# A change to a kernel

A Trainium2 kernel in raw Bass. Each change is traced through the code before it is run; then its result is given, and at the end why.

## The inputs

From the reference program:

~~~python
D_MODEL = 2048
BATCH = 1
SEQ = 256
DEPTH = 1
D_MIX = D_MODEL
HG_DK = 128
HG_DV = 128
HG_WIDTH = D_MIX // 2
HG_HEADS = HG_WIDTH // HG_DV
HG_QK = HG_HEADS * HG_DK
GDN_DK = 128
GDN_DV = 128
GDN_WIDTH = D_MIX - HG_WIDTH
GDN_HEADS = GDN_WIDTH // GDN_DV
GDN_QK = GDN_HEADS * GDN_DK
CONV_K = 4
CHUNK = 64
D_FF = 4 * D_MODEL
N_MOD = 6
EPS = 1e-6
HG_COLS = 2 * HG_QK + 2 * HG_WIDTH
GDN_CONV_CH = 2 * GDN_QK + GDN_WIDTH
GDN_COLS = GDN_CONV_CH + GDN_WIDTH + 2 * GDN_HEADS
IN_COLS = HG_COLS + GDN_COLS
MEM_LEN = 256
HEAD_DIM = 64
A_WIDTH = 3 * D_MODEL // 8
A_HEADS = A_WIDTH // HEAD_DIM
A_PATTERNS = ((128, 1), (512, 4), (2048, 16))
B_WIDTH = D_MODEL // 4
B_HEADS = B_WIDTH // HEAD_DIM
BLOCK_Q = 128
C_HEADS = 4
C_VW = 3 * D_MODEL // 8
C_DV = C_VW // C_HEADS
C_DK = C_DV // 2
C_KW = C_HEADS * C_DK
C_GATE_RANK = 16
C_GATE_TAU = 16.0
C_CHUNK = 64
MIX_WIDTH = A_WIDTH + B_WIDTH + C_VW
PROJ_WIDTH = sum(PROJ_SPLITS)
CROSS_HEADS = 4
CROSS_DH = 128
CONV_W = 3
def setup_inputs(seed=0):
    out = dict(first_inputs(seed))
    for name, value in second_inputs(seed + 1).items():
        if name != "x":
            out[name + "_2"] = value
    return out
def setup_inputs(seed=0):
    import zlib
    import numpy as np
    out = dict(_drawn_inputs(seed))
    spreads = {}
    factors = {'post_mix_norm': 2.737,
     'pre_ffn_norm': 2.821,
     'post_ffn_norm': 2.968,
     'hg_norm': 3.543,
     'gdn_norm': 4.416,
     'mem_norm_2': 7.797,
     'f_bias_2': 64.0,
     'c_gate_b_2': 4.271,
     'c_norm_2': 3.324,
     'norm_cross_2': 8.0,
     'conv_b_2': 36.177,
     'norm_ffn_2': 8.0}
    for name, (base, spread) in spreads.items():
        noise = np.random.default_rng([zlib.crc32(name.encode()), seed]).standard_normal(out[name].shape)
        drawn = base * np.exp(spread * noise) if base else spread * noise
        out[name] = __import__('jax').numpy.asarray(drawn.astype(out[name].dtype))
    for name, factor in factors.items():
        out[name] = (out[name] * factor).astype(out[name].dtype)
    return out
~~~

## The kernel

This version passes the check below. Parts that the changes do not touch are left out, as marked.

~~~python
import numpy as np
import concourse.bass as bass
from concourse import mybir
from contextlib import ExitStack
F32 = mybir.dt.float32
F32R = mybir.dt.float32r
U8 = mybir.dt.uint8
ALU = mybir.AluOpType
ACT = mybir.ActivationFunctionType
AX = mybir.AxisListType.X
ds = bass.ds
D, T = 2048, 256
KT = D // 128
TT = T // 128
# ... lines 15 to 19 left out
EPS = 1e-6
# ... lines 21 to 25 left out
XH, XD = 4, 128
DFF2 = 5504
UW = 1024
RAWN, SPN = 4, 4
# ... lines 30 to 35 left out
class Chunk:
    def __init__(self, w, row0, col0, kn, width, lhs, out, row_step=0, col_step=0, ada=None, phase=None, mid=0, pair=False,
                 fill=(), turned=None):
        self.w, self.row0, self.col0, self.kn, self.width = w, row0, col0, kn, width
        self.lhs, self.out, self.row_step, self.col_step = lhs, out, row_step, col_step
        self.ada, self.phase, self.mid = ada, phase, mid
        self.tiles = None
# ... lines 43 to 49 stand in the diff
    def ada_after(self, j):
        return self.mid * (j == 1) if self.mid else int(bool(self.ada) and j in self.ada)
    def load_of(self, j):
# ... lines 53 to 55 left out
def number(segments, first_loads, mod_sums, first_out):
    u, n, done, signals = 0, len(first_loads), [1] * 4, [1] * 4
# ... lines 58 to 61 left out
    for iters, chunks in segments:
        for i in range(iters):
            for c in chunks:
# ... lines 65 to 80 left out
                now["end"] = dict(u=u, done=list(done), banks=c.banks, width=c.width, half=c.half, out=c.out,
                                  col=c.out[2] + i * c.out[3])
# ... lines 83 to 99 left out
    tail.at = dict(u=u, n=n, ada=ada, done=list(done), signals=list(signals), prev=prev["end"])
# ... lines 101 to 117 left out
    count = (d <= 128).astype(int) + (d % 4 == 0) + (d % 16 == 0)
# ... lines 119 to 126 left out
def block_pair(nc, a, out, stop=None):
    with ExitStack() as ctx:
        sems = {}
        def S(name):
            if name not in sems:
                sems[name] = ctx.enter_context(nc.semaphore(name))
            return sems[name]
        def psb(name, shape, dt=F32):
# ... lines 135 to 142 left out
        MOD = psb("modulation", [128, 4, D])
        CF = psb("tables", [128, 6, 128])
        CM = psb("masks", [128, NMASK, 128], U8)
        COLS = psb("columns", [128, 384])
        ROWS = psb("small_rows", [128, 496])
        GATES = psb("gates", [128, 10, 16])
        SM = psb("small", [128, 256])
# ... lines 150 to 158 left out
        LH, LL, P = region(*LT, ("proj", [128, TT, INC], F32))
# ... lines 160 to 164 left out
        LH2, LL2, X, Y, L2H, L2L, NAT, VEC = region(
# ... lines 166 to 176 left out
        PS = ctx.enter_context(nc.psum_tensor("banks", [128, 8, 512], F32))
# ... lines 178 to 190 left out
        def ck(name, row0, col0, kn, width, lhs, outp, **kw):
            return Chunk(a[name], row0, col0, kn, width, lhs, outp, **kw)
        first = (LH, LL)
        second = (LH2, LL2)
        hid = (L2H, L2L)
        def whole(name, out_kind, tensor, cols, lhs=second, kn=KT, hooks0=None):
            chunks = []
            for c0 in range(0, cols, UW):
                w = min(UW, cols - c0)
                chunks.append(ck(name, 0, c0, kn, w, lhs, (out_kind, tensor, c0, 0), phase=hooks0 if c0 == 0 else None))
            return chunks
        def in1(j, phase=None, ada=None, col0=0):
# ... lines 203 to 205 left out
        def down1(c, step=0, phase=None, ada=(None, None), lhs=hid, second_half="none"):
            return [ck("w_ff2", c * UW, h * UW, 8, UW, lhs, ("add", Y, h * UW, 0), row_step=step * UW,
                       phase=phase if h == 0 else second_half, ada=ada[h]) for h in range(2)]
        MODF = MOD[:, :, :].rearrange("p c d -> p (c d)")
        NATG, NATV = MOD[:, 0, :].rearrange("p (t n) -> p t n", t=TT), MOD[:, 1, :].rearrange("p (t n) -> p t n", t=TT)
# ... lines 211 to 218 stand in the diff
            return [ck("w_down_2", c * UW, h * UW, kn, UW, lhs, ("add", X, h * UW, 0), row_step=step * UW,
                       phase=phase if h == 0 else second_half) for h in range(2)]
        MEM_KV = MOD[:, 2, :]
# ... lines 222 to 233 left out
        stages = {
            "mix1": [(1, whole("w_out", "post", Y, D, hooks0="mix1"))],
            "ffn1": [(1, [up1(0, phase="norm_ffn1", ada=mod_loads(6, 4, 3, 5, 6, 7))]), (1, [up1(1, phase="hid1_first", ada=mod_loads(7, 0, 0, 1, 2, 3))]),
                     (6, down1(0, 1, "hid_wait") + [up1(2, 1, "hid1")]),
                     (1, down1(6, phase="hid_wait", ada=(mod_loads(7, 4, 1, 3), mod_loads(7, 6, 1, 3)), second_half="hid1_tail")),
                     (1, down1(7, phase="hid1_last", lhs=second))],
            "in2": [(1, whole("w_in_2", "copy", P2, INC2 - 8, hooks0="norm_in2"))],
            "mix2": [(1, [ck("w_out_2", r0, h * UW, kn, UW, (P2R, P2R), ("add", X, h * UW, 0), phase=ph if h == 0 else None)
# ... lines 242 to 248 stand in the diff
                           (1, down2(3, phase="hid_wait") + up2(5, 0, ("hid2", None))),
                           (1, down2(4, phase="hid_wait", second_half="hid2_tail")),
                           (1, down2(5, phase="hid2_last", lhs=second))]
# ... lines 252 to 254 left out
        for c in (stages["mix1"][0][1][-1], stages["ffn1"][-1][1][-1], stages["mix2"][0][1][-1], stages["co"][0][1][-1],
                  stages["ffn2"][-1][1][-1]):
            c.staggered = True
# ... lines 258 to 263 stand in the diff
        stages["mix1"][0][1][0].fill = KEY_FILL
        stages["ffn1"][0][1][0].fill = VALUE_FILL[0]
# ... lines 266 to 274 left out
        for name, part in stages.items():
# ... lines 276 to 283 left out
        RELEASE, TAIL = number(segs, FIRST_LOADS, DVE_SUMS, ("copy", P, 4 * UW, 0))
        round_of, r = {}, 0
# ... lines 286 to 290 left out
        def sp_chunk(sp, c, i):
            n = c.at["n"]
            def load(dst, src, whole=True):
                nonlocal n
                if n >= RAWN:
                    kind, value = RELEASE[n - RAWN]
# ... lines 297 to 356 left out
        def dve_chunk(dve, c, i, hooks, evac):
            for k in range(c.kn):
# ... lines 359 to 362 left out
                dve.tensor_tensor(WLO[:, u % SPN, 0:c.width], raw_unit(c, n, k),
                                  WHI[:, u % SPN, 0:c.width].bitcast(F32), ALU.subtract).then_inc(S("low_made"), 1)
                if c.ada and k % 2 == 1 and k // 2 in c.ada:
                    half_row, pair = c.ada[k // 2]
                    acc = MODF[:, half_row * UW:half_row * UW + UW]
                    m = n + 1
                    dve.wait_ge(S(f"weights_in{m % RAWN}"), landed(m))
# ... lines 370 to 376 stand in the diff
            if done is not None:
                dve.wait_ge(S("ada_used"), done)
            dve.scalar_tensor_tensor(out=acc, in0=row, scalar=COLS[:, 112 + kt:113 + kt], in1=acc,
                                     op0=ALU.mult, op1=ALU.add).then_inc(S("ada_used"), 1)
        def pe_chunk(pe, c, i, hooks):
# ... lines 382 to 428 left out
            for k in range(c.kn):
                hooks(c, k, i)
                pe.wait_ge(S("low_made"), val(c.at["u"] + k + 1, c.du, i))
                for h, w in halves if k < by_unit else ():
# ... lines 433 to 438 stand in the diff
        def out_banks(c, i, kinds):
            p = c.at["prev"]
# ... lines 441 to 443 left out
            for b in range(p["banks"]):
                h, t = divmod(b, 2)
                count = val(p["done"][b], c.ddone[b], i)
                last = b == p["banks"] - 1 and p["u"] is not None
                unit = val(p["u"], c.du, i) if last else None
                yield (b, t, h, min(p["half"], p["width"] - p["half"] * h), count, (S("unit_used"), unit) if last else
                       (S(f"bank_done{b}"), DONE_BUT_LAST(c, b, i)), val(p["col"], q["col"] - p["col"], i))
        def DONE_BUT_LAST(c, b, i):
# ... lines 452 to 458 stand in the diff
                    dst, lo = dst[h], col
# ... lines 460 to 467 stand in the diff
                act_square(act, "post_mix", b + 4 * (col // UW), PS[:, b, 0:w], PARTS["post_mix"][:, t, col // 512 + h:col // 512 + h + 1])
        def dve_evac(dve, c, i):
            for b, t, h, w, count, (sem, value), col in out_banks(c, i, ("post",)):
                dve.wait_ge(sem, value)
                dve.wait_ge(S("squares_summed"), SQUARES_BEFORE["post_mix"] + b + 4 * (col // UW) + 1)
                dve.tensor_tensor(Y[:, t, col + 512 * h:col + 512 * h + w], PS[:, b, 0:w],
                                  MOD[:, 0, col + 512 * h:col + 512 * h + w], ALU.mult).then_inc(S(f"bank_free{b}"), 1)
            for b, t, h, w, count, (sem, value), col in out_banks(c, i, ("add",)):
                dve.wait_ge(sem, value)
                o = c.at["prev"]["out"][1][:, t, col + 512 * h:col + 512 * h + w]
                dve.tensor_tensor(o, o, PS[:, b, 0:w], ALU.add).then_inc(S(f"bank_free{b}"), 1)
# ... lines 479 to 485 left out
        def pe_round(pe, r, rows, kt0, nk, i=None, step=0, f0=0):
# ... lines 487 to 494 left out
        def act_round(act, r, lh, kt0, nk, i=None, step=0):
# ... lines 496 to 499 left out
        def dve_round(dve, r, lh, ll, kt0, nk, nhigh, i=None, step=0, hstep=0):
# ... lines 501 to 505 left out
        def pe_split(pe, name, rows, nk=KT, ready=None, first=0, wait=True):
            if ready:
                pe.wait_ge(*ready)
            r0 = round_of[name]
            for j in range(first, first + nk, 2):
                pe_round(pe, r0 + j // 2, rows, j, 2)
            if wait:
                pe.wait_ge(S("round_free"), r0 + (first + nk) // 2)
# ... lines 514 to 518 left out
        def pair_waits(name, *steps):
            def wait(k):
                return lambda pe: pe.wait_ge(S("round_free"), round_of[name] + k + 1)
            fns = [wait(k) for k in range(KT // 2)]
            for k, f in steps:
                fns[k] = both(f, fns[k])
            return fns
        def tile_waits(name, *steps):
            def wait(k):
                def f(pe):
                    pe.wait_ge(S("round_free"), round_of[name] + k // 2 + 1)
                return f
            fns = [wait(k) if k % 2 == 0 else None for k in range(KT)]
            for k, f in steps:
                fns[k] = both(f, fns[k]) if fns[k] else f
            return fns
        def act_split(act, name, lh, nk=KT, first=0):
            for j in range(first, first + nk, 2):
                act_round(act, round_of[name] + j // 2, lh, j, 2)
        def dve_split(dve, name, lh, ll, nk=KT, first=0):
            for j in range(first, first + nk, 2):
                dve_round(dve, round_of[name] + j // 2, lh, ll, j, 2, nhigh_of[name] + j // 2 + 1)
        class Chain:
            n = 0
            def __init__(self, eng):
                self.eng = eng
            def __call__(self, ins):
                Chain.n += 1
                ins.then_inc(S("vector_step"), 1)
                self.eng.wait_ge(S("vector_step"), Chain.n)
        NORMS = ["norm_in", "mem", "hg_heads", "gdn_heads", "post_mix", "pre_ffn", "post_ffn", "mix_in", "gla_heads",
# ... lines 550 to 552 left out
        SQUARES = dict(post_mix=8, pre_ffn=4, post_ffn=6, mix_in=4, cross_in=6, ffn2_in=6, final=6)
        PARTS = {n: SM[:, c0:c0 + TT * m].rearrange("p (t j) -> p t j", t=TT) for n, c0, m in (
            ("post_mix", 64, 4), ("pre_ffn", 72, 2), ("post_ffn", 76, 3), ("mix_in", 82, 2), ("cross_in", 86, 3), ("ffn2_in", 64, 3), ("final", 70, 3))}
        def before(counts):
            return {n: sum(counts(x) for x in NORMS[:m]) for m, n in enumerate(NORMS)}
# ... lines 558 to 569 stand in the diff
                for b in (t, 2 + t):
                    act.wait_ge(S(f"bank_free{b}"), c.at["done"][b])
                act_square(act, name, t, rows[:, t, 0:UW], PARTS[name][:, t, 0:1])
        def act_squares_last_half(act, name, rows, done):
            for b in range(4):
                h, t = divmod(b, 2)
                act.wait_ge(S(f"bank_free{b}"), done[b])
                act_square(act, name, TT + b, rows[:, t, UW + 512 * h:UW + 512 * h + 512], PARTS[name][:, t, 1 + h:2 + h])
# ... lines 578 to 582 left out
        def dve_rstd(dve, name, t=None, stat=None, n=D):
            if stat is None:
                dve.wait_ge(S("squares_summed"), SQUARES_BEFORE[name] + t + 1)
                stat = rstd(name, t)
            dve.tensor_scalar(stat, stat, 1.0 / n, EPS, ALU.mult, ALU.add).then_inc(S("mean_ready"), 1)
            dve.wait_ge(S("rstd_ready"), MEANS_BEFORE[name] + (t or 0) + 1)
        def dve_rstd_joint(dve, link, name):
            m = NORMS.index(name)
            stat = SM[:, 2 * m:2 * m + TT]
            dve.wait_ge(S("squares_summed"), SQUARES_BEFORE[name] + SQUARES[name])
            link(dve.tensor_reduce(stat, PARTS[name], AX, ALU.add))
            dve.tensor_scalar(stat, stat, 1.0 / D, EPS, ALU.mult, ALU.add).then_inc(S("mean_ready"), 1)
            dve.wait_ge(S("rstd_ready"), MEANS_BEFORE[name] + 1)
        def dve_rstd_pieces(dve, link, name, t):
            part, stat = PARTS[name], rstd(name, t)
            dve.wait_ge(S("squares_summed"), SQUARES_BEFORE[name] + 2 * t + 2)
            link(dve.tensor_tensor(stat, part[:, t, 0:1], part[:, t, 1:2], ALU.add))
            dve.tensor_scalar(stat, stat, 1.0 / D, EPS, ALU.mult, ALU.add).then_inc(S("mean_ready"), 1)
            dve.wait_ge(S("rstd_ready"), MEANS_BEFORE[name] + t + 1)
        def pool_rstd(pool, name, stat=None):
# ... lines 603 to 606 left out
                nc.gpsimd.tensor_tensor(x, x, MINUS_HALF[:, 0:x.shape[1]], ALU.pow).then_inc(S("rstd_ready"), 1)
# ... lines 608 to 611 left out
        MEM_GAIN = COLS[:, 240:256]
        GAIN0, BIAS0, BIAS1 = COLS[:, 224:240], COLS[:, 352:368], COLS[:, 368:384]
        SHIFT_COL, SCALE_COL = GATES[:, 1, :], GATES[:, 0, :]
# ... lines 615 to 672 left out
            def f(act):
                act.wait_ge(S("mem_in"), 16)
                act.activation(MEM_SPARE, MEM_ROWS[:, t, :], ACT.Square, accum_out=rstd("mem", t)).then_inc(
                    S("squares_summed"), 1)
                act.wait_ge(S("squares_summed"), SQUARES_BEFORE["mem"] + t + 1)
            return f
        def act_memory_scale(t):
            def f(act):
                act.wait_ge(S("rstd_ready"), MEANS_BEFORE["mem"] + t + 1)
                act.activation(MEM_ROWS[:, t, :], MEM_ROWS[:, t, :], ACT.Copy, scale=rstd("mem", t)).then_inc(
                    S("rows_scaled"), 1)
# ... lines 684 to 688 left out
                dve.tensor_scalar(stat, stat, 1.0 / D, EPS, ALU.mult, ALU.add).then_inc(S("mean_ready"), 1)
        def pe_memory_turn(j):
            def f(pe):
                if j == 0:
                    pe.wait_ge(S("rows_scaled"), 2 * TT)
                    pe.wait_ge(S("round_free"), round_of["mem"])
                pe_round(pe, round_of["mem"] + j, MEM_ROWS, 2 * j, 2)
            return f
        def act_memory_turn(j):
            def f(act):
                r = round_of["mem"] + j
                act.wait_ge(S("round_ready"), r + 1)
                for k in range(2):
                    last = act.activation(MEM_TURNED[:, 2 * j + k, :], PS[:, 4 + r % 4, T * k:T * k + T], ACT.Copy,
                                          scale=MEM_GAIN[:, 2 * j + k:2 * j + k + 1])
                last.then_inc(S("round_free"), 1)
# ... lines 705 to 1006 left out
                    dve.tensor_tensor(k, k, self.halves(self.kT, t, m)[0], ALU.mult).then_inc(self.s("keys"), 1)
# ... lines 1008 to 1060 left out
                dve.tensor_tensor(self.qm[:, 1, :], self.qm[:, 1, :], self.qT[:, 1, :], ALU.mult).then_inc(self.s("keys"), 1)
# ... lines 1062 to 1070 left out
                dve.tensor_scalar(stat, stat, 1.0 / dv, EPS, ALU.mult, ALU.add).then_inc(S("mean_ready"), 1)
# ... lines 1072 to 1085 left out
        def cols(x, c0, n=GRP):
# ... lines 1087 to 1096 left out
        def bank_cols(b0, nb):
            return PS[:, b0:b0 + nb, :].rearrange("p b n -> p (b n)")
# ... lines 1099 to 1157 left out
            def f(act):
                if n == 1 and j == 0:
                    act.wait_ge(S("round_free"), CONVS)
                c0 = (4 + n) * GRP
                last = act.activation(P[:, j, c0:c0 + GRP], P[:, j, c0:c0 + GRP], ACT.Silu)
                if j == 1:
                    last.then_inc(S("conv_silu"), 1)
            return f
        def act_qk_square(n, sq, done):
            def f(act):
                act.wait_ge(S("conv_silu"), done)
                act.activation(QK_SQUARES[sq], (G0, G1)[n], ACT.Square).then_inc(S("qk_squared"), 1)
# ... lines 1170 to 1178 left out
            def f(pe):
                pe.wait_ge(S("qk_squared"), n + 1)
                for e in range(16):
                    t, h = divmod(e, H1)
                    mm = nc.tensor.matmul(PS[:, 4 + 2 * n, e:e + 1], of_head(QK_SQUARES[n], h, 128 * t, 128), ONES[:, 0:1], start=True,
                                          stop=True)
                mm.then_inc(S("norms_summed"), 1)
# ... lines 1186 to 1404 left out
            def f(dve):
                dve.wait_ge(S("norm_roots"), 1)
                dve.wait_ge(S("v_turned"), 1)
                dve.tensor_tensor(heads3(RHS, t), slots(t).rearrange("p (h n) -> p h n", h=H1), by_head(6, t),
                                  ALU.mult).then_inc(S("rhs_made"), 1)
# ... lines 1410 to 1594 left out
        def dve_norm_piece(dve, link, name, c0, c1, w, shift=None):
# ... lines 1596 to 1605 left out
        def pool_norm_ffn1(pool):
# ... lines 1607 to 1611 left out
            pool.dma_start(MEM_HERE[:, :, :].rearrange("p k t -> p (k t)"), a["memory_turned"]).then_inc(S("mem_in"), 16)
            pool.dma_start(X[:, :, :], a["x"].rearrange("(t p) d -> p t d", p=128)).then_inc(S("x2_in"), 16)
# ... lines 1614 to 1617 left out
        def pe_mod_sum(pe, row, steps):
            pe.wait_ge(S("ada_used"), steps)
            if row:
                pe.wait_ge(S("mod_copied"), row)
            else:
                pe.wait_ge(S("round_free"), round_of["mix1"] + 8)
# ... lines 1624 to 1651 stand in the diff
            def dve_first(dve):
                link = Chain(dve)
                residual(dve, link)
# ... lines 1655 to 1657 left out
            def dve_rows(dve):
                dve_norm_piece(dve, Chain(dve), NORM_OF[name], UW, D, w, shift)
            def dve_second(dve):
# ... lines 1661 to 1674 stand in the diff
            pe_mod_sum(pe, 2, ADA_IN + KT)
        def pe_mod0(pe):
            pe_mod_sum(pe, 0, ADA_IN)
        def pe_mod1(pe):
            pe_mod_sum(pe, 1, ADA_IN)
        def dve_mod0(dve):
            dve.wait_ge(S("vecs_in"), 32)
            dve.wait_ge(S("mod_summed"), 1)
            dve.tensor_tensor(MOD[:, 0, :], bank_cols(4, 4), VEC[:, :], ALU.mult).then_inc(S("mod_copied"), 1)
        def act_mod1(act):
            act.wait_ge(S("mod_summed"), 2)
            act.activation(MOD[:, 1, :], bank_cols(4, 4), ACT.Copy).then_inc(S("mod_copied"), 1)
# ... lines 1687 to 1702 left out
                def f(pe, c, i):
                    base, step = HID[id(c)], 4 if i is not None else 0
                    if j == 0:
                        pe.wait_ge(S("hid_squared"), val(4 * base + 4, 4 if i is not None else 0, i))
                    pe_round(pe, round_of["hid1"] + 4 * base + j, NAT, 2 * j, 2, i, step)
                return f
            def act_j(j):
                def f(act, c, i):
                    act_round(act, round_of["hid1"] + 4 * HID[id(c)] + j, L2H, 2 * j, 2, i, 4 if i is not None else 0)
                return f
            def dve_j(j):
                def f(dve, c, i):
                    r = 4 * HID[id(c)] + j
                    st = 4 if i is not None else 0
                    dve_round(dve, round_of["hid1"] + r, L2H, L2L, 2 * j, 2, nhigh_of["hid1"] + r + 1, i, st, st)
                return f
            return dict(pe=[pe_j(j) for j in range(4)], act=[act_j(j) for j in range(4)], dve=[dve_j(j) for j in range(4)])
        HID, AT = {}, {}
# ... lines 1721 to 1736 left out
                def f(pe):
                    if j == 0:
                        pe.wait_ge(S("hid_squared"), 32)
                    pe_round(pe, round_of["hid1_last"] + j, NAT, 2 * j, 2)
# ... lines 1741 to 1796 left out
        LBF = LB[:, :, :].rearrange("p j n -> p (j n)")
# ... lines 1798 to 1804 left out
        MAXES, SUMS = SM[:, 32:48], SM[:, 48:64]
        BPS = (4, 6, 7, 5)
        CROSS_ROW = LBF[:, 6144:8192]
# ... lines 1808 to 2237 left out
                out_low(r)
        GATE_AT = stages["in2"][0][1][4].at
        CROSS_TAIL = stages["mix2"][0][1][-1]
        def pool_norm_cross(pool):
            pool_rstd(pool, "cross_in")
# ... lines 2243 to 2253 stand in the diff
        def memory_value(s, h):
            c0 = 1024 + 512 * (h // 2) + 256 * s + 128 * (h % 2)
            return MEM_KV[:, c0:c0 + 128]
        def x_turn(pe, src, b0):
            for h in range(XH):
                for t in range(TT):
                    tr = nc.tensor.transpose(PS[:, b0 + h // 2, 256 * (h % 2) + 128 * t:256 * (h % 2) + 128 * t + 128],
                                             src[:, t, 128 * h:128 * h + 128], IDENT)
            tr.then_inc(S("x_turned"), 1)
# ... lines 2263 to 2268 stand in the diff
        def q_copied(h):
            return S(f"bank_free{h}"), Q_CHUNKS[h // 2].at["done"][h] + 1
        def pe_x_score(h):
            def f(pe):
                pe.wait_ge(*q_copied(h))
                if h >= 2:
                    pe.wait_ge(S("round_free"), ROUND_X + h - 1)
                for t in range(TT):
                    mm = nc.tensor.matmul(x_bank(h)[:, 256 * t:256 * t + 256], XQT[:, h, 128 * t:128 * t + 128],
                                          XKT[:, h, :], start=True, stop=True)
                mm.then_inc(S("x_scored"), 1)
# ... lines 2280 to 2293 left out
            def f(pe):
                pe.wait_ge(S("xp_copied"), h + 1)
                for s in range(TT):
                    mm = nc.tensor.matmul(x_bank(h)[:, 0:T], memory_value(s, h), XP[:, h % 2, 256 * s:256 * s + 256],
                                          start=(s == 0), stop=(s == 1))
                mm.then_inc(S("round_ready"), 1)
# ... lines 2300 to 2302 left out
        def act_x_query(h):
            def f(act):
                c = Q_CHUNKS[h // 2]
                if h % 2:
                    act.wait_ge(S("unit_used"), c.at["u"] + c.kn)
                else:
                    act.wait_ge(S(f"bank_done{h}"), c.at["signals"][h] + 1)
                act.activation(XQT[:, h, :], PS[:, h, 0:T], ACT.Copy).then_inc(S(f"bank_free{h}"), 1)
            return f
        def act_x_exps(h):
            def f(act):
                act.wait_ge(S("x_maxed"), h + 1)
                if h >= 2:
                    act.wait_ge(S("xp_turned"), h - 1)
# ... lines 2317 to 2323 stand in the diff
            def f(act):
                act.wait_ge(S("xp_turned"), h + 1)
                if h >= 2:
                    act.wait_ge(S("round_ready"), ROUND_X + h - 1)
                act.activation(XP[:, h % 2, :], PS[:, 6 + h % 2, :], ACT.Copy).then_inc(S("xp_copied"), 1)
            return f
# ... lines 2330 to 2345 stand in the diff
                Chain(dve)(dve.reciprocal(XSUM[:, 2 * h:2 * h + 2], XSUM[:, 2 * h:2 * h + 2]))
                for t in range(TT):
                    e = XE[:, h % 2, 256 * t:256 * t + 256]
                    last = dve.tensor_scalar(e, e, XSUM[:, 2 * h + t:2 * h + t + 1], None, ALU.mult)
                last.then_inc(S("x_normed"), 1)
            return f
# ... lines 2352 to 2358 stand in the diff
                for h in heads:
                    f(h)(eng)
            return run
# ... lines 2362 to 2368 stand in the diff
                               both(pair(act_x_copy, 2, 3), pair(act_x_high, 2, 3))],
                          dve=[None, both(pair(dve_x_max, 2, 3), pair(dve_x_norm, 2, 3)), None, pair(dve_x_low, 2, 3)])
        def pool_norm_ffn2(pool):
            pool.wait_ge(S("unit_used"), AT["norm_cross"]["u"])
            pool.dma_start(VEC[:, :], row_vector("norm_ffn_2")).then_inc(S("vecs_in"), 16)
            pool_rstd(pool, "ffn2_in")
            pool.wait_ge(S("h_ready"), 12)
            pool.dma_start(VEC[:, :], row_vector("norm_final_2")).then_inc(S("vecs_in"), 16)
        CO_TAIL, FFN2_TAIL = stages["co"][0][1][1], stages["ffn2"][-1][1][1]
# ... lines 2378 to 2388 stand in the diff
        GT = MOD[:, 2, :].rearrange("p (k t) -> p k t", k=8)
        for phase, turns in (("hid2_gates", (0, 1)), ("hid2_values", (0, 1)), ("hid2", (4,))):
            for c, n in zip((c for _, cs in segs for c in cs if c.phase == phase), turns):
                HID[id(c)] = n
        waits2 = [c for _, cs in segs for c in cs if c.phase == "hid_wait" and c.w is a["w_down_2"]]
        LOWS_BEFORE = {}
        for c, n in zip(waits2, (0, 3, 4)):
            LOWS_BEFORE[id(c)] = 4 * n + 4
        def hid2_step(value, q, at, nk, apart, last_q=3, hi=L2H, lw=L2L):
# ... lines 2398 to 2402 left out
            def act_f(act, c=None, i=None):
# ... lines 2404 to 2406 left out
                dst, func, done = ((GT, ACT.Silu, "gate_silu"), (hi, ACT.Copy, "hid_high2"))[value]
# ... lines 2408 to 2412 left out
            def dve_f(dve, c=None, i=None):
# ... lines 2414 to 2420 left out
                if not value:
                    if n:
                        dve.wait_ge(S("hid_low2"), val(seen - 4, step, i))
                    for tap in (2, 1, 0):
                        for k in range(nk):
# ... lines 2426 to 2428 left out
                            src, dst = bank[:, k, 0:T - sh], GT[:, kt, sh:T]
# ... lines 2430 to 2442 left out
                    dve.tensor_tensor(g, g, bank[:, 0:nk, :], ALU.mult).then_inc(S("round_free"), 1)
# ... lines 2444 to 2476 left out
        phases = [*[(f"conv{n}", with_narrow1(n, conv_fns(n))) for n in range(3)],
# ... lines 2478 to 2486 left out
                  ("mix1", dict(pe=tile_waits("mix1", (0, pe_mix1), (7, pe_gdn_split), (9, pe_mod0), (11, pe_mod1), (13, pe_mod2)),
# ... lines 2488 to 2491 left out
                  ("hid1", hid1_fns(4)), ("hid1_first", {eng: [None] * 3 + fns + ([None] * 2 + [lambda dve, c, i: clear_y(dve)] if eng == "dve" else []) for eng, fns in hid1_fns(4).items()}), ("hid_wait", dict(pe=[wait_hidden])), ("hid1_tail", last_hid1()),
                  ("hid1_last", dict(pe=[pe_hid1_made])),
# ... lines 2494 to 2502 stand in the diff
        pool_order = list(POOL)
        def act_end(act):
            act_squares_last_half(act, "final", X, TAIL.at["done"])
        def dve_end(dve):
# ... lines 2507 to 2509 left out
            dve.wait_ge(S("vecs_in"), 112)
# ... lines 2511 to 2591 left out
        add(name, array if name in _WHOLE else array[0])
# ... lines 2593 to 2604 left out
~~~

## The check

Each version is built for the chip and then run in the instruction-level simulator with its race detector on. The run must end, and the outputs must be finite and agree with the reference within bounds. A version can fail by a data race, a semaphore race, a deadlock, NaN or inf, wrong values, a read of memory that it has not written, or a refusal by the build. The simulator fills memory that was never written with NaN and refuses most reads of bytes that still belong to an earlier tile. The race detector takes semaphore waits and drains, with what follows from them, as order. Queue order serves between TensorE's matmuls and transposes, except in the row-tile case below; on another engine it does not order a compute instruction's write after an earlier compute instruction's read, whatever the distance. It also counts as data races, when nothing orders them, two engines on one PSUM bank and 32-partition quadrant, reads included; two matmuls from different row tiles of one tiling mode into one bank and quadrant; and two Pool instructions in which different Q7 cores both read or both write the same 16 partitions, the cores being counted from each operand's start partition. A wait on an engine's compute instruction covers its earlier compute instructions. Most reads of SBUF or PSUM bytes last written under another tensor's name are refused, padding included.

## Change 1, to the kernel above

~~~diff
--- before.py
+++ after.py
@@ -43,7 +43,7 @@
         self.fill = fill
         self.lag = 1 if phase and phase.startswith("norm_") else 2
         self.staggered = False
-        self.act_lag = self.evac_at = self.lag
+        self.act_lag = self.evac_at = self.dve_evac = self.lag
         self.pair, self.half = pair, width // 2 if pair else 512
         self.banks = TT * (-(-width // self.half)) if width else 0
         self.turned, self.bank0 = turned is not None, turned or 0
@@ -211,8 +211,8 @@
         def up2(c, step=0, phases=(None, None)):
             w = min(UW, DFF2 - c * UW)
             if 2 * w <= UW:
-                return [ck("w_up_2", 0, c * UW, KT, 2 * w, second, ("copy", (NATV, NATG), 0, 0), phase=phases[0], pair=True)]
-            return [ck("w_up_2", 0, (1 - g) * DFF2 + c * UW, KT, w, second, ("copy", (NATG, NATV)[g], 0, 0),
+                return [ck("w_up_2", 0, c * UW, KT, 2 * w, second, ("scaled", (NATV, NATG), 0, 0), phase=phases[0], pair=True)]
+            return [ck("w_up_2", 0, (1 - g) * DFF2 + c * UW, KT, w, second, ("scaled", (NATG, NATV)[g], 0, 0),
                        col_step=step * UW, phase=phases[g]) for g in range(2)]
         def down2(c, step=0, phase=None, lhs=hid, second_half="none"):
             kn = min(8, (DFF2 - c * UW) // 128)
@@ -242,7 +242,7 @@
                           for r0, kn, ph in ((0, 10, "w_out_ab"), (1280, 6, "w_out_c")) for h in range(2)])],
             "cq": [(1, [ck("w_cq_2", 0, 256 * p, 8, 512, second, ("turned", None, 0, 0), phase=("norm_cross", "cross_first")[p],
                            turned=2 * p) for p in range(2)])],
-            "co": [(1, whole("w_co_2", "add", X, D, kn=4, hooks0="cross"))],
+            "co": [(1, whole("w_co_2", "add", X, D, lhs=tuple(z[:, 8:8 + XH, :] for z in second), kn=XH, hooks0="cross"))],
             "ffn2": [(1, up2(0, phases=("norm_ffn2", None))), (1, up2(1, phases=("hid2_gates", "hid2_values")))],
         }
         stages["ffn2"] += [(3, down2(0, 1, "hid_wait") + up2(2, 1, ("hid2_gates", "hid2_values"))),
@@ -258,6 +258,9 @@
         for c in stages["cq"][0][1]:
             c.staggered = True
         stages["co"][0][1][0].lag = stages["co"][0][1][0].act_lag = 0
+        for c, n in ((stages["cq"][0][1][0], 1), (stages["ffn2"][0][1][0], 2)):
+            c.lag = c.act_lag = 0
+            c.dve_evac = n
         for n, c in enumerate(stages["in2"][0][1][1:] + stages["mix2"][0][1]):
             c.act_lag = 3
             c.evac_at = 2 if 1 <= n <= 4 else 3
@@ -370,7 +373,7 @@
                     for j in range(2):
                         ada_step(dve, acc, RAW[:, m % RAWN, j, :], 2 * pair + j,
                                  c.at["ada"] + 2 * sum(c.ada_after(x) for x in range(k // 2)) + j)
-                if k == c.lag:
+                if k == c.dve_evac:
                     evac(dve, c, i)
                 hooks(c, k - c.lag, i)
         def ada_step(dve, acc, row, kt, done):
@@ -433,6 +436,8 @@
                     for t in range(TT):
                         products(k, h, w, t)
             for h, w in halves if c.staggered else ():
+                if h == 1 and c.phase == "co_tail":
+                    hooks(c, c.kn, i)
                 for t in range(TT):
                     for k in (c.kn - 2, c.kn - 1):
                         products(k, h, w, t)
@@ -452,7 +457,7 @@
             base, step = c.at["signals"][b], c.step["signals"][b] - c.at["signals"][b] if i is not None else 0
             return val(base, step, i)
         def act_evac(act, c, i):
-            for b, t, h, w, count, (sem, value), col in out_banks(c, i, ("copy", "relu")):
+            for b, t, h, w, count, (sem, value), col in out_banks(c, i, ("copy", "relu", "scaled")):
                 kind, dst = c.at["prev"]["out"][0:2]
                 act.wait_ge(sem, value)
                 if c.at["prev"]["half"] < 512:
@@ -460,8 +465,11 @@
                 else:
                     lo = col + 512 * h
                 o = dst[:, t, lo:lo + w] if isinstance(lo, int) else dst[:, t, ds(lo, w)]
-                act.activation(o, PS[:, b, 0:w], ACT.Relu if kind == "relu" else ACT.Copy).then_inc(
-                    S(f"bank_free{b}"), 1)
+                if kind == "scaled":
+                    act.activation(o, PS[:, b, 0:w], ACT.Copy, scale=rstd("ffn2_in", t)).then_inc(S(f"bank_free{b}"), 1)
+                else:
+                    act.activation(o, PS[:, b, 0:w], ACT.Relu if kind == "relu" else ACT.Copy).then_inc(
+                        S(f"bank_free{b}"), 1)
             for b, t, h, w, count, (sem, value), col in out_banks(c, i, ("post",)):
                 act.wait_ge(sem, value)
                 act.wait_ge(S("mod_copied"), 3)
@@ -558,12 +566,14 @@
         SQUARES_BEFORE = before(lambda n: SQUARES.get(n, TT) if n in NSQ else 0)
         ROWS_BEFORE = before(lambda n: dict(pre_ffn=4, mix_in=4).get(n, 0))
         MEANS_BEFORE = before(lambda n: 1 if n.endswith("heads") or n in JOINT else TT)
+        LATE_NORMS = ("cross_in", "ffn2_in")
         JUNK = PS[:, 4:6, :].rearrange("p b n -> p (b n)")
         def rstd(name, t):
             m = NORMS.index(name)
             return SM[:, 2 * m + t:2 * m + t + 1]
         def act_square(act, name, n, src, total):
-            act.activation(JUNK[:, 0:src.shape[1]], src, ACT.Square, accum_out=total).then_inc(S("squares_summed"), 1)
+            junk = NAT[:, 1, :] if name in LATE_NORMS and n >= TT else JUNK
+            act.activation(junk[:, 0:src.shape[1]], src, ACT.Square, accum_out=total).then_inc(S("squares_summed"), 1)
             act.wait_ge(S("squares_summed"), SQUARES_BEFORE[name] + n + 1)
         def act_squares_first_half(act, name, rows, c):
             for t in range(TT):
@@ -1624,28 +1634,20 @@
             for b in range(4):
                 mm = nc.tensor.matmul(PS[:, 4 + b, :], ONES, MOD[:, row, 512 * b:512 * b + 512], start=True, stop=True)
             mm.then_inc(S("mod_summed"), 1)
-        def norm_steps(name, squares, residual, w, shift=None, fill=None, keys=False):
+        def norm_steps(name, squares, residual, w, shift=None, fill=None):
             h0 = H_BEFORE[name]
             def pe_part(n, first, nk):
                 def f(pe):
                     if fill and n == 1:
                         pe_memory_values(pe, *fill[0:2])
-                    if keys and n == 1:
-                        pe.wait_ge(S("mem_in"), 64)
-                        x_turn(pe, MEM_KV[:, 0:1024].rearrange("p (t n) -> p t n", t=TT), 6)
                     if fill and n == 2:
                         pe.wait_ge(S("native_copied"), 2 + fill[2])
-                    if keys and n == 2:
-                        pe.wait_ge(S("x_copied"), 1)
                     pe_split(pe, name, Y, nk, ready=(S("h_ready"), h0 + n), first=first, wait=False)
                 return f
             def act_first(act):
                 squares(act)
                 if fill:
                     act_memory_values(act, fill[2])
-                if keys:
-                    act.wait_ge(S("x_turned"), 1)
-                    act.activation(XKT.rearrange("p h t -> p (h t)"), bank_cols(6, 2), ACT.Copy).then_inc(S("x_copied"), 1)
                 act_split(act, name, LH2, 4)
             def act_part(first, nk):
                 return lambda act: act_split(act, name, LH2, nk, first=first)
@@ -1661,14 +1663,38 @@
                 dve_split(dve, name, LH2, LL2, 4, first=4)
             def dve_third(dve):
                 dve_split(dve, name, LH2, LL2, 8, first=8)
-            if keys:
-                return dict(pe=pair_waits(name, (0, pe_part(1, 0, 4)), (1, pe_part(2, 4, 4)), (3, pe_part(3, 8, 8))),
-                            act=[act_first, act_part(4, 4), None, act_part(8, 8)],
-                            dve=[dve_first, dve_rows, dve_second, dve_third])
             return dict(pe=tile_waits(name, (0, pe_part(1, 0, 4)), (1, pe_part(2, 4, 4)), (4, pe_part(3, 8, 8))),
                         act=[act_first, act_part(4, 4), None, None, act_part(8, 8)] +
                         ([None] * 8 + [act_values_stored(fill[2])] if fill else []),
                         dve=[dve_first, dve_rows, dve_second, None, dve_third])
+        def late_turn(name, part, first, nk):
+            def f(pe):
+                if first == 0:
+                    pe.wait_ge(S("squares_summed"), SQUARES_BEFORE[NORM_OF[name]] + TT)
+                pe_split(pe, name, Y, nk, ready=(S("h_ready"), H_BEFORE[name] + part), first=first, wait=False)
+            return f
+        def late_high(name, first, nk):
+            return lambda act: act_split(act, name, LH2, nk, first=first)
+        def late_low(name, first, nk):
+            return lambda dve: dve_split(dve, name, LH2, LL2, nk, first=first)
+        def late_gain(w, vecs, done, *cuts):
+            def f(dve):
+                dve.wait_ge(S("vecs_in"), vecs)
+                for b in range(4):
+                    dve.wait_ge(S(f"bank_free{b}"), done[b])
+                for c0, c1 in zip(cuts, cuts[1:]):
+                    for t in range(TT):
+                        last = dve.tensor_tensor(Y[:, t, c0:c1], X[:, t, c0:c1], w[:, c0:c1], ALU.mult)
+                    last.then_inc(S("h_ready"), 1)
+            return f
+        def late_mean(name):
+            def f(dve):
+                m = NORMS.index(name)
+                stat = SM[:, 2 * m:2 * m + TT]
+                dve.wait_ge(S("squares_summed"), SQUARES_BEFORE[name] + SQUARES[name])
+                Chain(dve)(dve.tensor_reduce(stat, PARTS[name], AX, ALU.add))
+                dve.tensor_scalar(stat, stat, 1.0 / D, EPS, ALU.mult, ALU.add).then_inc(S("mean_ready"), 1)
+            return f
         H_BEFORE = dict(norm_ffn1=0, norm_in2=3, norm_cross=6, norm_ffn2=9)
         NORM_OF = dict(norm_ffn1="pre_ffn", norm_in2="mix_in", norm_cross="cross_in", norm_ffn2="ffn2_in")
         def pe_mod2(pe):
@@ -2243,11 +2269,25 @@
         def act_mix2_tail(act):
             act.wait_ge(S("mixed_low"), 8)
             act_squares_first_half(act, "cross_in", X, CROSS_TAIL)
-        def residual_cross(dve, link):
-            dve.wait_ge(S("vecs_in"), 80)
-            dve_rstd_joint(dve, link, "cross_in")
-        norm_cross = norm_steps("norm_cross", lambda act: act_squares_last_half(act, "cross_in", X, AT["norm_cross"]["done"]),
-                                residual_cross, CROSS_ROW, keys=True)
+        def pe_keys_turned(pe):
+            pe.wait_ge(S("mem_in"), 64)
+            pe.wait_ge(S("round_free"), round_of["norm_cross"] + 4)
+            x_turn(pe, MEM_KV[:, 0:1024].rearrange("p (t n) -> p t n", t=TT), 6)
+        def pe_last_rows(pe):
+            pe.wait_ge(S("x_copied"), 1)
+            late_turn("norm_cross", 3, 12, 4)(pe)
+        def act_cross_stats(act):
+            act_squares_last_half(act, "cross_in", X, AT["norm_cross"]["done"])
+            act.wait_ge(S("x_turned"), 1)
+            act.activation(XKT.rearrange("p h t -> p (h t)"), bank_cols(6, 2), ACT.Copy).then_inc(S("x_copied"), 1)
+        mix2_tail = dict(pe=[None] * 5 + [late_turn("norm_cross", 1, 0, 8)], act=[act_mix2_tail],
+                         dve=[late_gain(CROSS_ROW, 80, CROSS_TAIL.at["done"], 0, UW)])
+        norm_cross = dict(pe=pair_waits("norm_cross", (1, pe_keys_turned), (3, late_turn("norm_cross", 2, 8, 4)), (4, pe_last_rows)),
+                          act=[late_high("norm_cross", 0, 8), None, act_cross_stats, None, late_high("norm_cross", 8, 4),
+                               late_high("norm_cross", 12, 4)],
+                          dve=[late_low("norm_cross", 0, 8), None,
+                               late_gain(CROSS_ROW, 80, AT["norm_cross"]["done"], UW, UW + 512, D), late_mean("cross_in"),
+                               late_low("norm_cross", 8, 4), late_low("norm_cross", 12, 4)])
         YF = Y[:, :, :].rearrange("p t d -> p (t d)")
         XQT = YF[:, 0:1024].rearrange("p (h t) -> p h t", h=XH)
         XKT = MOD[:, 3, 1024:2048].rearrange("p (h t) -> p h t", h=XH)
@@ -2263,6 +2303,7 @@
         XE = YF[:, 2048:3072].rearrange("p (r x) -> p r x", r=2)
         XP = YF[:, 3072:4096].rearrange("p (r x) -> p r x", r=2)
         XMAX, XSUM = SM[:, 152:160], SM[:, 160:168]
+        X_SCALE, X_MINUS = SM[:, 176:178], SM[:, 178:180]
         Q_CHUNKS, ROUND_X = stages["cq"][0][1], round_of["cross"]
         def x_bank(h):
             return PS[:, 4 + h % 2, :]
@@ -2317,7 +2358,7 @@
                 for t in range(TT):
                     m = 2 * h + t
                     last = act.activation(XE[:, h % 2, 256 * t:256 * t + 256], x_bank(h)[:, 256 * t:256 * t + 256],
-                                          ACT.Exp, bias=XMAX[:, m:m + 1], scale=XD ** -0.5, accum_out=XSUM[:, m:m + 1])
+                                          ACT.Exp, bias=XMAX[:, m:m + 1], scale=X_SCALE[:, t:t + 1], accum_out=XSUM[:, m:m + 1])
                 last.then_inc(S("x_exped"), 1)
             return f
         def act_x_copy(h):
@@ -2330,16 +2371,20 @@
         def act_x_high(h):
             def f(act):
                 act.wait_ge(S("round_ready"), ROUND_X + h + 1)
-                act.wait_ge(S("unit_used"), Q_CHUNKS[1].at["u"] + 2)
-                act.activation(LH2[:, h, :], x_bank(h)[:, 0:T], ACT.Copy).then_inc(S("round_high"), 1)
+                act.wait_ge(S("unit_used"), Q_CHUNKS[1].at["u"] + 5 + h // 2)
+                act.activation(LH2[:, 8 + h, :], x_bank(h)[:, 0:T], ACT.Copy).then_inc(S("round_high"), 1)
             return f
         def dve_x_max(h):
             def f(dve):
                 dve.wait_ge(S("x_scored"), h + 1)
                 Chain(dve)(dve.tensor_reduce(XMAX[:, 2 * h:2 * h + 2], x_bank(h).rearrange("p (t s) -> p t s", t=TT), AX, ALU.max))
-                dve.tensor_scalar(XMAX[:, 2 * h:2 * h + 2], XMAX[:, 2 * h:2 * h + 2], -XD ** -0.5, None,
-                                  ALU.mult).then_inc(S("x_maxed"), 1)
+                dve.tensor_tensor(XMAX[:, 2 * h:2 * h + 2], XMAX[:, 2 * h:2 * h + 2], X_MINUS, ALU.mult).then_inc(S("x_maxed"), 1)
             return f
+        def dve_x_scale(dve):
+            m = NORMS.index("cross_in")
+            dve.wait_ge(S("rstd_ready"), MEANS_BEFORE["cross_in"] + 1)
+            Chain(dve)(dve.tensor_scalar(X_SCALE, SM[:, 2 * m:2 * m + TT], XD ** -0.5, None, ALU.mult))
+            Chain(dve)(dve.tensor_scalar(X_MINUS, X_SCALE, -1.0, None, ALU.mult))
         def dve_x_norm(h):
             def f(dve):
                 dve.wait_ge(S("x_exped"), h + 1)
@@ -2352,7 +2397,7 @@
         def dve_x_low(h):
             def f(dve):
                 dve.wait_ge(S("round_high"), nhigh_of["cross"] + h + 1)
-                dve.tensor_tensor(LL2[:, h, :], x_bank(h)[:, 0:T], LH2[:, h, :].bitcast(F32), ALU.subtract).then_inc(S("round_free"), 1)
+                dve.tensor_tensor(LL2[:, 8 + h, :], x_bank(h)[:, 0:T], LH2[:, 8 + h, :].bitcast(F32), ALU.subtract).then_inc(S("round_free"), 1)
             return f
         def pair(f, *heads):
             def run(eng):
@@ -2362,7 +2407,7 @@
         cross_first = dict(pe=[None, pair(pe_x_score, 0, 1), None, None, pair(pe_x_turn, 0, 1), pair(pe_x_value, 0, 1)],
                            act=[pair(act_x_query, 0, 1), None, pair(act_x_exps, 0, 1), None, pair(act_x_copy, 0, 1),
                                 pair(act_x_high, 0, 1)],
-                           dve=[None, pair(dve_x_max, 0, 1), pair(dve_x_norm, 0, 1), None, None, pair(dve_x_low, 0, 1)])
+                           dve=[dve_x_scale, pair(dve_x_max, 0, 1), pair(dve_x_norm, 0, 1), None, None, pair(dve_x_low, 0, 1)])
         cross_last = dict(pe=[both(pair(pe_x_score, 2, 3), pe_x_split(2)), pe_x_turn(2),
                               both(pe_x_turn(3), both(pair(pe_x_value, 2, 3), pe_x_split(3))), pe_x_split(4)],
                           act=[None, pair(act_x_query, 2, 3), pair(act_x_exps, 2, 3),
@@ -2378,11 +2423,18 @@
         def act_co_tail(act):
             act.wait_ge(S("round_free"), ROUND_X + XH)
             act_squares_first_half(act, "ffn2_in", X, CO_TAIL)
-        def residual_ffn2(dve, link):
-            dve.wait_ge(S("vecs_in"), 96)
-            dve_rstd_joint(dve, link, "ffn2_in")
-        norm_ffn2 = norm_steps("norm_ffn2", lambda act: act_squares_last_half(act, "ffn2_in", X, AT["norm_ffn2"]["done"]),
-                               residual_ffn2, VEC)
+        def act_ffn2_stats(act):
+            act_squares_last_half(act, "ffn2_in", X, AT["norm_ffn2"]["done"])
+        def act_ffn2_scale(act):
+            act.wait_ge(S("rstd_ready"), MEANS_BEFORE["ffn2_in"] + 1)
+        co_tail = dict(pe=[None] * 4 + [late_turn("norm_ffn2", 1, 0, 8)], act=[act_co_tail],
+                       dve=[late_gain(VEC, 96, CO_TAIL.at["done"], 0, UW)])
+        norm_ffn2 = dict(pe=tile_waits("norm_ffn2", (5, late_turn("norm_ffn2", 3, 8, 8))),
+                         act=[None, late_high("norm_ffn2", 0, 8), None, None, act_ffn2_stats, None, None,
+                              late_high("norm_ffn2", 8, 8), None, None, act_ffn2_scale],
+                         dve=[None, late_low("norm_ffn2", 0, 8), None,
+                              late_gain(VEC, 96, AT["norm_ffn2"]["done"], UW, UW + 512, D), None, late_mean("ffn2_in"), None,
+                              late_low("norm_ffn2", 8, 8)])
         def act_ffn2_tail(act):
             act.wait_ge(S("round_free"), round_of["hid2"] + 44)
             act_squares_first_half(act, "final", X, FFN2_TAIL)
@@ -2494,9 +2546,9 @@
                   ("ffn1_tail", dict(pe=[None, pe_ffn1_tail], act=[None, None, act_ffn1_tail],
                                      dve=[None, dve_ffn1_gate, None, dve_ffn1_rows])),
                   ("norm_in2", norm_in2),
-                  ("mix2_tail", dict(act=[act_mix2_tail])), ("norm_cross", norm_cross),
+                  ("mix2_tail", mix2_tail), ("norm_cross", norm_cross),
                   ("cross_first", cross_first), ("cross", cross_last),
-                  ("norm_ffn2", norm_ffn2), ("co_tail", dict(act=[act_co_tail])), ("ffn2_tail", dict(act=[act_ffn2_tail])),
+                  ("norm_ffn2", norm_ffn2), ("co_tail", co_tail), ("ffn2_tail", dict(act=[act_ffn2_tail])),
                   ("hid2", hid2), ("hid2_gates", apart_steps(0, GATES_AT)), ("hid2_values", apart_steps(1, VALUES_AT)), ("hid2_tail", hid2_tail), ("hid2_last", hid2_last)]
         POOL = {"mix1": pool_mix1, "norm_ffn1": pool_norm_ffn1, "norm_in2": pool_norm_in2, "mix2": pool_mix2,
                 "norm_cross": pool_norm_cross, "norm_ffn2": pool_norm_ffn2}
~~~

### Trace

1. Hunks in order.
   - `Chunk` gains `dve_evac`.
   - `up2` outputs take kind "scaled".
   - `co` takes lhs tiles 8..11 of LH2/LL2.
   - The first `cq` and `ffn2` chunks get lag and act_lag 0 and `dve_evac` 1 and 2.
   - `dve_chunk` evacuates at `dve_evac`.
   - The PE staggered tail gains a hook at index kn for co_tail.
   - `act_evac` scales by `rstd("ffn2_in", t)`.
   - `act_square` can use NAT[:,1,:] as junk.
   - `norm_steps` loses `keys`; the `late_*` helpers are added.
   - mix2_tail, norm_cross, co_tail and norm_ffn2 are rebuilt (Y, LH2, LL2, banks 4-7, h_ready, round_*).
   - X_SCALE and X_MINUS are SM 176:180; the exponent scale, maxima and head tiles 8+h change.

2. `dve_evac`. It is frozen at construction, so the co chunk whose lag is set to 0 now evacuates at k=2. Its predecessor is a "turned" `cq` chunk, a kind that `dve_evac` does not handle, so nothing moves. For `cq` chunk 0 the adds of the last mix2 chunk run at k=1; for ffn2 at k=2. Does PE at k=0 need those banks before DVE gets there? DVE needs only ring slots for units 0..2, and SPN is 4. In ffn2, unit 2 reuses the slot of co unit 2, which PE retires in its staggered tail without help from ffn2. No cycle. Other lag settings may sit in lines left out.

3. mix2_tail. The last mix2 chunk has kn=6. DVE at k=2 evacuates, then `late_gain(..., 0, UW)` waits vecs_in 80 and the four `bank_free` counts, which close the add-then-read of X on its own engine. It writes Y columns 0..1023 for both t and raises h_ready to 7. ACT at k=3 squares the first half into banks 4,5. PE at k=5 waits squares_summed +2 and h_ready 6+1=7, then issues four rounds. So junk writes in banks 4,5 precede the transposes, and ACT's earlier `mixed_low` wait of 8 covers the attention's last rounds. Does Y overlap P2R, still being read? The layout is left out; nothing printed shows an overlap. The DMA of CROSS_ROW also sits in left-out lines: `pool_norm_cross` contains only `pool_rstd`, so it is issued earlier on Pool.

4. norm_cross. ACT k=0 copies rounds r0..r0+3 high and DVE k=0 makes the lows, so round_free reaches r0+4. PE k=1 waits for that and turns the keys into banks 6,7. ACT k=2 does four squares into NAT (after the k=1 adds), waits x_turned and copies XKT. DVE k=2 makes h_ready 8 and 9; k=3 makes the mean from 2+4=6 squares. PE k=3 waits h_ready 6+2=8 and uses r0+4, r0+5; PE k=4 waits x_copied and h_ready 9 for r0+6, r0+7. Do r0+4, r0+5 miss banks 6,7? The old code put keys in 6,7 beside rounds r0, r0+1 and held r0+2 until x_copied, which fits r0 a multiple of 4. PE k=4 waits r0+5, met by ACT and DVE at their k=4; unit 4 needs only the slot of unit 0. k=6 and k=7 need r0+7 and r0+8, given by k=5. No loop of waits.

5. Junk in NAT. The four 512-wide squares fit a UW row. Each is followed by a squares_summed wait, so ACT's rewrites are ordered. They start after `bank_free` for the last add, hence after the mix2 or co matmuls. NAT's float rows are not read in cross or ffn2 on printed lines.

6. Mathematics. q is unscaled, scores have query tokens on partitions, and the exponent scale is rstd·128^-0.5 per partition and t. XMAX is max times X_MINUS. `dve_x_scale` runs at k=2 of cross_first (lag 2), waits rstd_ready, and chains both writes; x_maxed then covers ACT's reads of X_SCALE. All four columns are written before use. Equal to the old normalisation apart from rounding.

7. LH2 tiles 8+h. Are they overwritten while the second `cq` chunk reads them? Eight units cover 16 tiles, so tiles 8,9 are unit 4 and 10,11 unit 5. The wait is u+5 for h=0,1 and u+6 for h=2,3: exact. PE passes unit 4 before its x_value hook at k=5, and ACT waits at k=7, so it can be met. LL2 follows through round_high. co reads the same tiles through the slices with kn=4.

8. co_tail. DVE k=2 writes Y columns 0..1023, i.e. YF 0:1024 and 2048:3072, where XQT and XE lived. `dve_x_low(3)` already waited round_high, which follows PE's last value matmuls, hence all scores and turns. ACT waits round_free ROUND_X+4 before banks 4,5 are reused, and PE waits those squares. The PE hook lies between h=0 and h=1, with no dependence on h=1.

9. norm_ffn2. ACT k=1 and DVE k=1 fill tiles 0..7, whose last readers were `cq` matmuls waited on by ACT and DVE. DVE k=3 makes h_ready 11, 12; PE k=5 waits 9+3=12. ACT k=7 overwrites tiles 8..15, after the k=4 `bank_free` waits prove co done; DVE is covered by its evacuation at k=2. PE k=8 needs r0+5, given by k=7. ACT k=10 waits rstd_ready, before the first "scaled" evacuation in the next chunk. `scale=` with a [128,1] operand on a Copy is already used for MEM_ROWS; the Trainium skill's ScalarE page allows per-partition pointer scales.

10. Counters. vecs_in: the DMA reaching 96 follows `pool_rstd(cross_in)`, hence both waits of 80; the one reaching 112 follows h_ready 12, hence both waits of 96. No wait can be met by another DMA's part increments, the hazard the Trainium skill's DMA page warns of. mean_ready still rises once per joint norm. "scaled" may be unknown to left-out lines that test the kind; the printed ones treat it.

11. Weighing. No fault follows from the printed lines. The riskiest new access is LH2 tile 8+h written while `cq` may read it, closed by `act_x_high`'s `act.wait_ge(S("unit_used"), Q_CHUNKS[1].at["u"] + 5 + h // 2)`. What remains is the layout of Y against P2R, and SM 176:180. The forecast is a pass.

Verdict before the run: it passes the check (chance of passing: 75 in 100).

### Result

The version passed the check. It also gave the right result on a Trainium2 chip.

## Why change 1 passed

A near version failed with a data race:

~~~text
RaceCondition: Single-core race (core 0)
READ(proj2_turned) without proper synchronization with prior op WRITE(hid_rows) which is Activation instruction #1010, but this READ is only synchronized with Activation instructions through #1008.
Prior Instruction I-3203 : ACT Activation wait:S[bank_free2]>=42 out=[dt.float32@hid_rows_set+1024:[[2048, 128], [1, 1024]], dt.float32@small_set+86:[[256, 128], [1, 1]]] in=[dt.float32@x2_rows_set:[[4096, 128], [1, 1024]], 0, 1, 0] func=ActivationFunctionType.Square  update:S[squares_summed]++1
[cut]
~~~

From that version to this one (the hunks that bear on the fault; 3 others are left out):

~~~diff
--- before.py
+++ after.py
@@ -573,5 +573,5 @@
             return SM[:, 2 * m + t:2 * m + t + 1]
         def act_square(act, name, n, src, total):
-            junk = NAT[:, 1, :] if name in LATE_NORMS else JUNK
+            junk = NAT[:, 1, :] if name in LATE_NORMS and n >= TT else JUNK
             act.activation(junk[:, 0:src.shape[1]], src, ACT.Square, accum_out=total).then_inc(S("squares_summed"), 1)
             act.wait_ge(S("squares_summed"), SQUARES_BEFORE[name] + n + 1)
@@ -1669,5 +1669,9 @@
                         dve=[dve_first, dve_rows, dve_second, None, dve_third])
         def late_turn(name, part, first, nk):
-            return lambda pe: pe_split(pe, name, Y, nk, ready=(S("h_ready"), H_BEFORE[name] + part), first=first, wait=False)
+            def f(pe):
+                if first == 0:
+                    pe.wait_ge(S("squares_summed"), SQUARES_BEFORE[NORM_OF[name]] + TT)
+                pe_split(pe, name, Y, nk, ready=(S("h_ready"), H_BEFORE[name] + part), first=first, wait=False)
+            return f
         def late_high(name, first, nk):
             return lambda act: act_split(act, name, LH2, nk, first=first)
@@ -2264,4 +2268,5 @@
             pool_rstd(pool, "cross_in")
         def act_mix2_tail(act):
+            act.wait_ge(S("mixed_low"), 8)
             act_squares_first_half(act, "cross_in", X, CROSS_TAIL)
         def pe_keys_turned(pe):
@@ -2417,4 +2422,5 @@
         CO_TAIL, FFN2_TAIL = stages["co"][0][1][1], stages["ffn2"][-1][1][1]
         def act_co_tail(act):
+            act.wait_ge(S("round_free"), ROUND_X + XH)
             act_squares_first_half(act, "ffn2_in", X, CO_TAIL)
         def act_ffn2_stats(act):
~~~

The easiest place to break is the scratch output of the early squares. `act_mix2_tail` runs inside the last mix2 chunk, whose matmuls still read `(P2R, P2R)`. Its `act_squares_first_half` calls have n = 0 and 1, and their `bank_free` waits prove only that the previous half of X has been added.

The near version used `NAT[:, 1, :] if name in LATE_NORMS`. Its I-3203 is such a call: output at `hid_rows_set+1024`, total at `small_set+86` (the first `cross_in` part), after `bank_free2`>=42. The message shows a read of `proj2_turned` touching those bytes; likely that is a TensorE matmul of this chunk.

`and n >= TT` prevents it. Calls 0 and 1 go to `JUNK`, PSUM banks 4 and 5; only calls 2 to 5 use NAT. They run in the next chunk, each after the `bank_free` count of its own bank's last add. The first waits only for bank 0 of the staggered last mix2 chunk, so what orders it after that chunk's remaining matmuls is not in the printed lines; the pass shows no race there.

Banks 4 and 5 then need order on both sides. `mixed_low` 8 and `round_free` `ROUND_X + XH` hold ACT back, and `SQUARES_BEFORE[NORM_OF[name]] + TT` holds back the transposes. The deciding rule, that an overlapping write and read on two engines need synchronization between them, comes from the message.

The trace in hindsight. The forecast was right. Step 3 decided it, placing the first-half squares in banks 4 and 5 before the transposes. Step 5 claims too much: the NAT squares begin "after `bank_free` for the last add, hence after the mix2 or co matmuls", but the loop waits for one bank before each square, and the first square waits only for bank 0, whose add can precede the staggered matmuls of the other banks. The trace never saw that NAT shares bytes with `proj2_turned`, and it called the LH2 tiles the riskiest access. Step 3's doubt about Y against P2R, the unseen handling of "scaled" in step 10, and SM 176:180 rested on left-out lines; the pass shows no fault there in the check. Step 4's "fits r0 a multiple of 4" is an inference from the old order.

To carry over. When scratch output of an early, overlapped instruction moves to another buffer, check which other tensor names share its bytes and whether the waits before each call cover their last reads; a wait that suffices for the late calls may not suffice for the early ones.
